# A change to a kernel

A Trainium2 kernel in Tile. Each change is traced through the code before it is run; then its result is given, and at the end why.

## The inputs

From the reference program:

~~~python
D_MODEL = 1024
BATCH = 1
SEQ = 512
DEPTH = 1
HEAD_DIM = 128
DSA_HEADS = 4
MOBA_HEADS = 4
IDX_HEADS = 8
IDX_DIM = 64
DSA_TOPK_MAX = 256
MOBA_BLOCK = 256
MOBA_TOPK = 3
D_FF = -(-8 * D_MODEL // 768) * 256
ROPE_THETA = 10000.0
EPS = 1e-6
NEG = -1e30
DSA_Q_BLOCK = 128
MOBA_Q_BLOCK = 32
DSA_W = DSA_HEADS * HEAD_DIM
MOBA_W = MOBA_HEADS * HEAD_DIM
IN_SIZES = (DSA_W, DSA_W, DSA_W, IDX_HEADS * IDX_DIM, IDX_DIM, IDX_HEADS,
            MOBA_W, MOBA_W, MOBA_W, D_MODEL, D_MODEL)
IN_W = sum(IN_SIZES)
N_MOD = 6
kernel_name = "hybrid_dsa_moba_gated_block"
_drawn_inputs = setup_inputs
def setup_inputs(seed: int = 0) -> dict:
    key = jax.random.key(seed)
    ks = jax.random.split(key, 16)
    f32 = jnp.float32
    def w(k, shape, fan_in):
        return jax.random.normal(k, shape, f32) * fan_in ** -0.5
    def gain(k, shape):
        return 1.0 + 0.02 * jax.random.normal(k, shape, f32)
    return {
        "x": jax.random.normal(ks[0], (BATCH, SEQ, D_MODEL), f32),
        "c": jax.random.normal(ks[1], (BATCH, D_MODEL), f32),
        "w_mod": w(ks[2], (DEPTH, D_MODEL, N_MOD * D_MODEL), D_MODEL),
        "b_mod": 0.02 * jax.random.normal(ks[3], (DEPTH, N_MOD * D_MODEL), f32),
        "g_mix_norm": gain(ks[4], (DEPTH, D_MODEL)),
        "g_ffn_norm": gain(ks[5], (DEPTH, D_MODEL)),
        "w_in": w(ks[6], (DEPTH, D_MODEL, IN_W), D_MODEL),
        "g_q_dsa": gain(ks[7], (DEPTH, HEAD_DIM)),
        "g_k_dsa": gain(ks[8], (DEPTH, HEAD_DIM)),
        "g_q_moba": gain(ks[9], (DEPTH, HEAD_DIM)),
        "g_k_moba": gain(ks[10], (DEPTH, HEAD_DIM)),
        "w_br_dsa": w(ks[11], (DEPTH, DSA_W, D_MODEL), DSA_W),
        "w_br_moba": w(ks[12], (DEPTH, MOBA_W, D_MODEL), MOBA_W),
        "w_out": w(ks[13], (DEPTH, D_MODEL, D_MODEL), D_MODEL),
        "w_gate_up": w(ks[14], (DEPTH, D_MODEL, 2 * D_FF), D_MODEL),
        "w_down": w(ks[15], (DEPTH, D_FF, D_MODEL), D_FF),
    }
def setup_inputs(seed=0):
    import zlib
    import numpy as np
    out = dict(_drawn_inputs(seed))
    spreads = {}
    factors = {'g_mix_norm': 7.535,
     'g_ffn_norm': 4.032,
     'g_q_dsa': 8.0,
     'g_k_dsa': 8.0,
     'g_q_moba': 8.0,
     'g_k_moba': 8.0}
    for name, (base, spread) in spreads.items():
        noise = np.random.default_rng([zlib.crc32(name.encode()), seed]).standard_normal(out[name].shape)
        drawn = base * np.exp(spread * noise) if base else spread * noise
        out[name] = __import__('jax').numpy.asarray(drawn.astype(out[name].dtype))
    for name, factor in factors.items():
        out[name] = (out[name] * factor).astype(out[name].dtype)
    return out
~~~

## The kernel

This version passes the check below. Parts that the changes do not touch are left out, as marked.

~~~python
from contextlib import ExitStack
import numpy as np
import concourse.bass as bass
import concourse.tile as tile
from concourse import mybir
from concourse.masks import make_identity
from concourse._compat import with_exitstack
F32 = mybir.dt.float32
F32R = mybir.dt.float32r
AF = mybir.ActivationFunctionType
ALU = mybir.AluOpType
AX = mybir.AxisListType
P = 128
S = 512
D = 1024
NT = S // P
NK = D // P
HD = 128
NH = 4
IH = 8
ID = 64
TOPK = 128
DFF = 2816
NF = DFF // P
EPS = 1e-6
NEG = -1e30
LOW = -3e38
SCALE = float(np.float32(HD) ** np.float32(-0.5))
IDX_SCALE = (IH ** -0.5) * (ID ** -0.5)
# ... lines 30 to 35 stand in the diff
def layer(ctx, tc, x, vecs, w_mod, w_in, g_q_dsa, g_k_dsa, g_q_moba, g_k_moba,
          w_br_dsa, w_br_moba, w_out, w_gate_up, w_down, cosh, sinh, cosi, sini, out):
    nc = tc.nc
    PS = bass.MemoryType.PSUM
    cp = ctx.enter_context(tc.tile_pool(name="cp", bufs=1))
    reg = ctx.enter_context(tc.tile_pool(name="reg", bufs=1))
    wp = ctx.enter_context(tc.tile_pool(name="wp", bufs=3))
    sm = ctx.enter_context(tc.tile_pool(name="sm", bufs=2))
    pp = ctx.enter_context(tc.tile_pool(name="pp", bufs=1, space=PS))
    NB = {"H": 4, "O": 4, "K": 4, "V": 2, "g": 16, "gu": 2, "s": 3, "pT": 2, "cg": 2}
    uid = [0]
    last_dma = [None]
    def t(tag, shape, dt=F32):
        uid[0] += 1
        return reg.tile(shape, dt, name=f"{tag}_{uid[0]}", tag=tag, bufs=NB[tag])
    def small(shape, dt=F32, bufs=4, tag=None):
        uid[0] += 1
        tag = tag or "m" + "_".join(str(v) for v in shape)
        return sm.tile(shape, dt, name=f"{tag}_{uid[0]}", tag=tag, bufs=bufs)
    NPB = {"acc": 4, "s": 2, "tr": 1, "pv": 1}
    def ps(tag, shape=(P, 512), dt=F32):
        uid[0] += 1
        return pp.tile(list(shape), dt, name=f"ps{tag}_{uid[0]}", tag="ps" + tag, bufs=NPB[tag])
    def split(hi, lo, src):
        nc.scalar.copy(hi, src)
        nc.vector.tensor_tensor(out=lo, in0=src, in1=hi.bitcast(F32), op=ALU.subtract)
    def mm3(acc, lh, ll, rh, rl, first, last):
        nc.tensor.matmul(acc, lh, rh, start=first, stop=False)
        nc.tensor.matmul(acc, lh, rl, start=False, stop=False)
        nc.tensor.matmul(acc, ll, rh, start=False, stop=last)
    def wchunk(parts, nk, width, hl=None, pri=True, eng=None):
        uid[0] += 1
        def body():
            st = wp.tile([P, nk, width], F32, name=f"st_{uid[0]}", tag="st")
            o = 0
            for src in parts:
                n = src.shape[1]
                last_dma[0] = nc.sync.dma_start(st[:, :, o:o + n], src.rearrange("(k p) n -> p k n", p=P))
                o += n
            if hl is None:
                h = wp.tile([P, nk, width], F32R, name=f"wh_{uid[0]}", tag="wh")
                l = wp.tile([P, nk, width], F32R, name=f"wl_{uid[0]}", tag="wl")
            else:
                h, l = hl
            nc.scalar.copy(h, st)
            (eng or nc.vector).tensor_tensor(out=l, in0=st, in1=h.bitcast(F32), op=ALU.subtract)
            return h, l
        if pri:
            with tc.high_priority():
                return body()
        return body()
    rows = t("pT", [72, P])
    nc.sync.dma_start(rows, vecs)
    wmv = w_mod.rearrange("(k p) n -> p k n", p=P)
    xv = x.rearrange("o (t p) d -> p (o t) d", p=P)
    def load_strip(k):
        strip = t("K", [P, 2, NK, P])
        for m in (1, 0):
            nc.sync.dma_start(strip[:, m], wmv[:, :, m * D + k * P:m * D + (k + 1) * P])
        return strip
    strips = [load_strip(0), load_strip(1)]
    xa = [t("O", [P, 2, D]) for _ in range(2)]
    for i in range(NT):
        nc.sync.dma_start(xa[i // 2][:, i % 2, :], xv[:, i, :])
    eye = t("pT", [P, P])
    one = cp.tile([P, 1], F32, name="one")
    mhalf = cp.tile([P, 4], F32, name="mhalf")
    cmask = cp.tile([P, S], F32, name="cmask")
    identr = cp.tile([P, P], F32R, name="identr")
    ident = identr.bitcast(F32)
    cols = cp.tile([P, 72], F32, name="cols")
    cs = cp.tile([P, NK], F32, name="cs")
    gmix, gffn, bm = cols[:, 8:16], cols[:, 16:24], cols[:, 24:72]
    bm1 = cp.tile([P, NK], F32, name="bm1")
    mcol = cp.tile([P, 48], F32, name="mcol")
    acol = cp.tile([P, 2, NK], F32, name="acol")
    ssx = cp.tile([P, NT], F32, name="ssx")
    Hh = [t("H", [P, 4, S], F32R) for _ in range(2)]
    Hl = [t("H", [P, 4, S], F32R) for _ in range(2)]
    def hk(k, a=0, b=S):
        return Hh[k // 4][:, k % 4, a:b], Hl[k // 4][:, k % 4, a:b]
    def rstd_of(ss, n, width):
        r = small([P, width])
        nc.gpsimd.tensor_scalar(r, ss, 1.0 / n, EPS, op0=ALU.mult, op1=ALU.add)
        nc.gpsimd.tensor_tensor(out=r, in0=r, in1=mhalf[:, :width], op=ALU.pow)
        return r
# ... lines 122 to 125 left out
    def first_group(k, wh, wl, between):
        hh, hl = hk(k)
        sls = [slice(i * P, (i + 1) * P) for i in range(NT)]
        for accs, ws, n, tiles in ((acc_k, slice(0, 512), 512, range(NT)),
                                   (acc_ia, slice(512, 832), N_IA, range(1, NT))):
            for i in tiles:
                nc.tensor.matmul(accs[i][:, :n], hh[:, sls[i]], wh[:, 0, ws], start=k == 0, stop=False)
                nc.tensor.matmul(accs[i][:, :n], hh[:, sls[i]], wl[:, 0, ws], start=False, stop=False)
            between()
            between = lambda: None
            for i in tiles:
                nc.tensor.matmul(accs[i][:, :n], hl[:, sls[i]], wh[:, 0, ws], start=False, stop=k == NK - 1)
    engines = {mybir.EngineType.PE, mybir.EngineType.Activation, mybir.EngineType.DVE, mybir.EngineType.Pool}
    with tc.manual_schedule(engines=engines):
        make_identity(nc, eye)
        nc.vector.memset(one, 1.0)
        nc.vector.memset(mhalf, -0.5)
        nc.vector.tensor_copy(identr, eye)
        pr = ps("tr", (P, 72))
        nc.tensor.transpose(pr, rows, ident[:72, :72])
        nc.vector.tensor_copy(cols, pr)
        nc.scalar.activation(cs, cols[:, 0:8], AF.Silu)
        nc.vector.tensor_scalar(bm1, bm[:, 8:16], 1.0, None, op0=ALU.add)
        nc.gpsimd.memset(cmask, 0.0)
        nc.gpsimd.affine_select(out=cmask, in_=cmask, pattern=[[-1, S]], compare_op=ALU.is_ge, fill=NEG,
                                base=S - P, channel_multiplier=1)
        pc = ps("tr", (P, 2))
        for m in (1, 0):
            for j in range(NK):
                nc.tensor.matmul(pc[:, m:m + 1], strips[0][:, m, j, :], cs[:, j:j + 1], start=j == 0,
                                 stop=j == NK - 1)
        junk = t("V", [P, D])
        xnT = [t("O", [P, 4, S]) for _ in range(2)]
        tags = ["tr", "pv", "s", "s"] + ["acc"] * 4
        sums = [None] * NK
        def add_up(k, j0, j1):
            if j0 == 0:
                sums[k] = t("gu", [P, 2, P])
            for j in range(j0, j1):
                for m in (1, 0):
                    dst = sums[k][:, m, :]
                    if j == 0:
                        nc.vector.tensor_scalar(dst, strips[k][:, m, 0, :], cs[:, 0:1], None, op0=ALU.mult)
                    else:
                        nc.vector.scalar_tensor_tensor(dst, strips[k][:, m, j, :], cs[:, j:j + 1], dst,
                                                       op0=ALU.mult, op1=ALU.add)
        shift_scale(0, pc)
        xps = [ps(g) for g in tags]
        for i in range(NT):
            xi = xa[i // 2][:, i % 2, :]
            nc.scalar.activation(junk, xi, AF.Square, accum_out=ssx[:, i:i + 1])
            r = rstd_of(ssx[:, i:i + 1], D, 1)
            nc.vector.tensor_scalar(xi, xi, r, None, op0=ALU.mult)
            for k in range(NK):
                nc.tensor.transpose(xps[k][:, i * P:(i + 1) * P], xi[:, k * P:(k + 1) * P], ident)
            add_up(1, 2 * i, 2 * i + 2)
        def modulate(k, src, eng):
            hf = t("s", [P, S])
            nc.scalar.activation(hf, src, AF.Identity, bias=mcol[:, k:k + 1], scale=acol[:, 0, k:k + 1])
            hh, hl = hk(k)
            nc.scalar.copy(hh, hf)
            eng.tensor_tensor(out=hl, in0=hf, in1=hh.bitcast(F32), op=ALU.subtract)
        def load_first(k):
            return wchunk([w_in[k * P:(k + 1) * P, C_KA:C_KA + 512], w_in[k * P:(k + 1) * P, C_QI:C_QI + N_IA]],
                          1, 832, pri=False, eng=nc.gpsimd)
        ws = [load_first(0)]
        strips.append(load_strip(2))
        for k in (4, 5):
            nc.vector.tensor_copy(xnT[1][:, k - 4, :], xps[k])
        modulate(0, xps[0], nc.vector)
        for k in (6, 7, 1, 2, 3):
            nc.scalar.copy(xnT[k // 4][:, k % 4, :], xps[k])
        acc_k = [ps("acc") for _ in range(NT)]
        acc_ia = [None] + [ps("pv"), ps("s"), ps("s")]
        for k in range(1, NK):
            ws.append(load_first(k))
            if k + 2 < NK:
                strips.append(load_strip(k + 2))
            pc = ps("tr", (P, 2))
            if k > 1:
                add_up(k, 2, NK)
            def sum_up():
                for m in (1, 0):
                    nc.tensor.matmul(pc[:, m:m + 1], sums[k][:, m, :], one, start=True, stop=True)
            first_group(k - 1, *ws[k - 1], sum_up)
            if k + 1 < NK:
                add_up(k + 1, 0, 2)
# ... lines 213 to 261 stand in the diff
    nc.gpsimd.dma_start(csi[:, 0], cosi.rearrange("(t p) d -> p t d", p=P))
# ... lines 263 to 343 stand in the diff
        cg = t("cg", [P, NT, HD])
        sg = t("cg", [P, NT, HD])
        hd = HD // 2
        gv = gb.rearrange("p (o d) -> p o d", o=1)
        nc.gpsimd.tensor_tensor(out=cg, in0=cosd, in1=gv.to_broadcast([P, NT, HD]), op=ALU.mult)
        nc.gpsimd.tensor_tensor(out=sg[:, :, 0:hd], in0=sind[:, :, 0:hd],
                                in1=gv[:, :, hd:].to_broadcast([P, NT, hd]), op=ALU.mult)
# ... lines 351 to 423 stand in the diff
            pg = ps("tr")
            for j in range(4):
                nc.tensor.matmul(pg[:, j * P:(j + 1) * P],
                                 mcol[:, j0 + half * 4 + j:j0 + half * 4 + j + 1].to_broadcast([P, P]), ident,
                                 start=True, stop=True)
            g = t("gu", [P, 512])
# ... lines 430 to 456 stand in the diff
                wh, wl = wchunk([wb[k2 * 256:(k2 + 1) * 256, half * 512:half * 512 + 512]], 2, 512)
                for kk in range(2):
                    k = 2 * k2 + kk
                    for f in range(4):
                        fs = slice(f * P, (f + 1) * P)
# ... lines 462 to 472 stand in the diff
    x1 = [t("V", [P, 2, D]) for _ in range(2)]
    for i in range(NT):
        nc.gpsimd.dma_start(x1[i // 2][:, i % 2, :], xv[:, i, :])
    def mk(k, i):
        sl = slice(i * P, (i + 1) * P)
        return Mh[k // 4][:, k % 4, sl], Ml[k // 4][:, k % 4, sl]
    def residual(acc, gt, i, half):
        hs = slice(half * 512, half * 512 + 512)
        tmp = t("s", [P, 512])
        nc.vector.tensor_tensor(out=tmp, in0=acc, in1=gt[half], op=ALU.mult)
        xs = x1[i // 2][:, i % 2, hs]
        nc.vector.tensor_tensor(out=xs, in0=xs, in1=tmp, op=ALU.add)
        return xs
    accs = [ps("acc") for _ in range(NT)]
    for k2 in range(NK // 2):
        wh, wl = wchunk([w_out[k2 * 256:(k2 + 1) * 256, 0:512]], 2, 512)
        for kk in range(2):
            k = 2 * k2 + kk
            for i in range(NT):
                mh, ml = mk(k, i)
                mm3(accs[i], mh, ml, wh[:, kk], wl[:, kk], k == 0, k == NK - 1)
    for i in range(NT):
        residual(accs[i], gtm, i, 0)
    wo = []
    for k in range(NK):
        hl = t("g", [P, 1, 512], F32R), t("g", [P, 1, 512], F32R)
        wo.append(wchunk([w_out[k * P:(k + 1) * P, 512:1024]], 1, 512, hl, pri=False))
    Gh = [t("H", [P, 4, S], F32R) for _ in range(2)]
    Gl = [t("H", [P, 4, S], F32R) for _ in range(2)]
    ss2 = cp.tile([P, NT, 2], F32, name="ss2")
    for i in range(NT):
        acc = ps("acc")
        for k in range(NK):
            mh, ml = mk(k, i)
            h, l = wo[k]
            mm3(acc, mh, ml, h[:, 0], l[:, 0], k == 0, k == NK - 1)
        residual(acc, gtm, i, 1)
        xr = x1[i // 2][:, i % 2, :]
        for half in range(2):
            junk = t("pT", [P, 512])
            nc.scalar.activation(junk, xr[:, half * 512:half * 512 + 512], AF.Square,
                                 accum_out=ss2[:, i, half:half + 1])
        sst = small([P, 1], tag="sst")
        nc.vector.tensor_tensor(out=sst, in0=ss2[:, i, 0:1], in1=ss2[:, i, 1:2], op=ALU.add)
        r = rstd_of(sst, D, 1)
        for half in range(2):
            xn = t("s", [P, 512])
            nc.vector.tensor_scalar(xn, xr[:, half * 512:half * 512 + 512], r, None, op0=ALU.mult)
            pt = ps("tr", (P, 4, P))
            for j in range(4):
                nc.tensor.transpose(pt[:, j, :], xn[:, j * P:(j + 1) * P], ident)
            hf = t("pT", [P, 4, P])
            for j in range(4):
                k = half * 4 + j
                nc.scalar.activation(hf[:, j, :], pt[:, j, :], AF.Identity, bias=mcol[:, 24 + k:25 + k],
# ... lines 528 to 534 stand in the diff
        accs = [ps(a) for a in tg]
        cg, cu = gi * 256, DFF + gi * 256
        def src(k0, n):
            rs = slice(k0 * P, (k0 + n) * P)
            return [w_gate_up[rs, cg:cg + 256], w_gate_up[rs, cu:cu + 256]]
        if gi == 0:
            w0 = []
            for k2 in range(NK // 2):
                w = t("O", [P, 2, 2, 512], F32R)
                w0.append(wchunk(src(2 * k2, 2), 2, 512, (w[:, 0], w[:, 1]), pri=False))
            for part in range(2):
                sl = slice(part * 256, part * 256 + 256)
                for k in range(NK):
                    for f in range(4):
                        fs = slice(f * P, (f + 1) * P)
                        mm3(accs[f][:, sl], w0[k // 2][0][:, k % 2, fs], w0[k // 2][1][:, k % 2, fs],
                            Gh[k // 4][:, k % 4, sl], Gl[k // 4][:, k % 4, sl], k == 0, k == NK - 1)
        else:
            for k2 in range(NK // 2):
                wh, wl = wchunk(src(2 * k2, 2), 2, 512)
                for kk in range(2):
                    k = 2 * k2 + kk
                    for f in range(4):
                        fs = slice(f * P, (f + 1) * P)
                        mm3(accs[f], wh[:, kk, fs], wl[:, kk, fs], Gh[k // 4][:, k % 4, :], Gl[k // 4][:, k % 4, :],
                            k == 0, k == NK - 1)
        if gi < 4:
            dst = [(t("g", [P, S], F32R), t("g", [P, S], F32R)) for _ in range(2)]
        else:
            b = t("K" if gi < 8 else "O", [P, 4, S], F32R)
            dst = [(b[:, 0, :], b[:, 1, :]), (b[:, 2, :], b[:, 3, :])]
        for f in range(2):
            sg = t("s", [P, S])
            nc.scalar.activation(sg, accs[f], AF.Silu)
# ... lines 569 to 574 stand in the diff
        hs = slice(half * 512, half * 512 + 512)
        for k2 in range(NF // 2):
            wh, wl = wchunk([w_down[k2 * 256:(k2 + 1) * 256, hs]], 2, 512)
            order = [(kk, i) for kk in range(2) for i in range(NT)]
            if k2 == NF // 2 - 1:
                order = [(kk, i) for i in range(NT) for kk in range(2)]
            for kk, i in order:
                k = 2 * k2 + kk
                sl = slice(i * P, (i + 1) * P)
                mm3(accs[i], act[k][0][:, sl], act[k][1][:, sl], wh[:, kk], wl[:, kk], k == 0, k == NF - 1)
        for i in range(NT):
            xs = residual(accs[i], gtf, i, half)
            nc.sync.dma_start(out.rearrange("o (t p) d -> p (o t) d", p=P)[:, i, hs], xs)
_INS = ["x", "vecs", "w_mod", "w_in", "g_q_dsa", "g_k_dsa", "g_q_moba",
        "g_k_moba", "w_br_dsa", "w_br_moba", "w_out", "w_gate_up", "w_down"]
_OUTS = [((1, S, D), "float32")]
def _rope(dim):
    inv = (10000.0 ** (-np.arange(0, dim, 2) / dim)).astype(np.float32)
    ang = np.arange(S, dtype=np.float32)[:, None] * inv[None, :]
    cos, sin = np.cos(ang), np.sin(ang)
    return (np.ascontiguousarray(np.concatenate([cos, cos], 1), dtype=np.float32),
            np.ascontiguousarray(np.concatenate([-sin, sin], 1), dtype=np.float32))
def kernel(**inputs):
    import concourse.bacc as _bacc
    from concourse.bass_utils import run_bass_kernel_spmd as _run
    nc = _bacc.Bacc("TRN2", target_bir_lowering=False, num_devices=1)
    arrays, args = {}, []
    feeds = []
    inputs["vecs"] = np.concatenate([np.asarray(inputs[n]).reshape(-1, P)
                                     for n in ("c", "g_mix_norm", "g_ffn_norm", "b_mod")])
    for name in _INS:
        a = np.ascontiguousarray(inputs[name])
        if name.startswith("w_"):
            a = a.reshape(a.shape[1:])
        feeds.append((name, a))
    for name, a in zip(("cosh", "sinh", "cosi", "sini"), _rope(HD) + _rope(ID)):
        feeds.append((name, a))
    for name, a in feeds:
        arrays[f"in_{name}_dram"] = a
        args.append(nc.dram_tensor(f"in_{name}_dram", a.shape, mybir.dt.from_np(a.dtype), kind="ExternalInput").ap())
    for i, (shape, dtype) in enumerate(_OUTS):
        dt = mybir.dt.from_np(np.dtype(dtype))
        args.append(nc.dram_tensor(f"out_{i}_dram", shape, dt, kind="ExternalOutput").ap())
# ... lines 618 to 622 left out
~~~

## The check

Each version is built for the chip and then run in the instruction-level simulator with its race detector on. The run must end, and the outputs must be finite and agree with the reference within bounds. A version can fail by a data race, a semaphore race, a deadlock, NaN or inf, wrong values, a read of memory that it has not written, or a refusal by the build. The simulator fills memory that was never written with NaN and refuses most reads of bytes that still belong to an earlier tile. Tile gives a tile its slot at its first write; tiles of one tag take their slots in the order in which the code first writes them, while other ready work may be reordered; a deadlock over slots is found when the kernel is built.

## Change 1, to the kernel above

~~~diff
--- before.py
+++ after.py
@@ -30,6 +30,7 @@
 C_QA, C_KA, C_VA, C_QI = 0, 512, 1024, 1536
 C_QB, C_KB, C_VB, C_GA, C_GB = 2120, 2632, 3144, 3656, 4680
 C_KI = 1856
+TOPK_STEP = (0, 3, 2, 2)
 N_IA = 320
 N_IB = 264
 @with_exitstack
@@ -213,49 +214,64 @@
             shift_scale(k, pc)
             modulate(k, xnT[k // 4][:, k % 4, :], nc.gpsimd)
         first_group(NK - 1, *ws[NK - 1], lambda: None)
-    def proj(col, n, accs, tiles=range(NT), mods=None):
-        for k2 in range(NK // 2):
-            wh, wl = wchunk([w_in[k2 * 256:(k2 + 1) * 256, col:col + n]], 2, n)
-            if mods is not None:
-                mod_step(mods + k2, last_dma[0])
-            for kk in range(2):
-                k = 2 * k2 + kk
-                hh, hl = hk(k)
-                for i in tiles:
-                    sl = slice(i * P, (i + 1) * P)
-                    mm3(accs[i][:, :n], hh[:, sl], hl[:, sl], wh[:, kk], wl[:, kk], k == 0, k == NK - 1)
-    mod_acc = {}
-    def mod_step(step, after):
-        half, k = divmod(step, NK)
-        base = 2 * D + half * 2048
-        if k == 0:
-            mod_acc[half] = t("O", [P, 2048])
-        acc = mod_acc[half]
-        ld = t("O", [P, 2048])
-        with tc.issue_after(after.ins):
-            nc.sync.dma_start(ld, w_mod[k * P:(k + 1) * P, base:base + 2048])
-        with tc.high_priority():
-            if k == 0:
-                nc.vector.tensor_scalar(acc, ld, cs[:, 0:1], None, op0=ALU.mult)
-            else:
-                nc.vector.scalar_tensor_tensor(acc, ld, cs[:, k:k + 1], acc, op0=ALU.mult, op1=ALU.add)
-        if k == NK - 1:
-            pc = ps("tr", (P, 16))
-            for j in range(16):
-                nc.tensor.matmul(pc[:, j:j + 1], acc[:, j * P:(j + 1) * P], one, start=True, stop=True)
-            j0 = 16 + half * 16
-            nc.vector.tensor_tensor(out=mcol[:, j0:j0 + 16], in0=pc, in1=bm[:, j0:j0 + 16], op=ALU.add)
-            if half:
-                nc.vector.tensor_scalar(acol[:, 1, :], mcol[:, 32:40], 1.0, None, op0=ALU.add)
-                nc.vector.tensor_tensor(out=acol[:, 1, :], in0=acol[:, 1, :], in1=gffn, op=ALU.mult)
-    def evac(accs):
-        raws = []
-        for i in range(NT):
-            raw = t("g", [P, NH, HD])
-            nc.scalar.copy(raw, accs[i].rearrange("p (h d) -> p h d", h=NH))
-            raws.append(raw)
-        return raws
-    raw_ka = evac(acc_k)
+    tasks = []
+    ready = set()
+    def step():
+        for g in list(tasks):
+            try:
+                next(g)
+            except StopIteration:
+                tasks.remove(g)
+    def wait(*flags):
+        while not all(f in ready for f in flags):
+            yield
+    def group(srcs, n, accs_of, mm, order, done):
+        accs = {}
+        nk = 2 * len(srcs)
+        chunks = []
+        for c, src in enumerate(srcs):
+            def unit(w, ks, js, last, c=c):
+                if not accs:
+                    accs.update(accs_of())
+                for a, b in ([(k, j) for j in js for k in ks] if last else [(k, j) for k in ks for j in js]):
+                    mm(accs[b], w[0][:, a], w[1][:, a], 2 * c + a, b, c == 0 and a == 0, 2 * c + a == nk - 1)
+                    if last and a == ks[-1]:
+                        done(b, accs[b])
+            last = c == len(srcs) - 1
+            h = (len(order) + 1) // 2
+            parts = [((0, 1), order[:h]), ((0, 1), order[h:])] if last else [((0,), order), ((1,), order)]
+            units = [lambda w, p=p, unit=unit, last=last: unit(w, p[0], p[1], last) for p in parts]
+            chunks.append((lambda src=src, n=n: wchunk(src, 2, n, pri=False), units))
+        return chunks
+    def drive(chunks, ahead=2, held=None):
+        ws = dict(held or {})
+        def load(c):
+            if c < len(chunks) and c not in ws:
+                ws[c] = chunks[c][0]()
+        for c in range(ahead):
+            load(c)
+        for c, (_, units) in enumerate(chunks):
+            for u, unit in enumerate(units):
+                unit(ws[c])
+                if u == 0:
+                    load(c + ahead)
+                step()
+            del ws[c]
+    def win(k2, col, n):
+        return [w_in[k2 * 256:(k2 + 1) * 256, col:col + n]]
+    def tok_mm(n):
+        def mm(acc, wh, wl, k, i, first, last):
+            hh, hl = hk(k)
+            sl = slice(i * P, (i + 1) * P)
+            mm3(acc[:, :n], hh[:, sl], hl[:, sl], wh, wl, first, last)
+        return mm
+    def feat_mm(rhs):
+        def mm(acc, wh, wl, k, f, first, last):
+            fs = slice(f * P, (f + 1) * P)
+            mm3(acc, wh[:, fs], wl[:, fs], *rhs(k), first, last)
+        return mm
+    def four(tag="acc"):
+        return lambda: {i: ps(tag) for i in range(4)}
     cosd = t("g", [P, NT, HD])
     sind = t("g", [P, NT, HD])
     csi = t("g", [P, 2, NT, ID])
@@ -263,81 +279,6 @@
     nc.gpsimd.dma_start(csi[:, 1], sini.rearrange("(t p) d -> p t d", p=P))
     nc.gpsimd.dma_start(cosd, cosh.rearrange("(t p) d -> p t d", p=P))
     nc.gpsimd.dma_start(sind, sinh.rearrange("(t p) d -> p t d", p=P))
-    qraw = [None]
-    for i in range(1, NT):
-        q = t("g", [P, 512])
-        nc.scalar.copy(q[:, 0:N_IA], acc_ia[i][:, :N_IA])
-        qraw.append(q)
-    acc_ib = [ps("acc") for _ in range(NT)]
-    proj(C_KI, N_IB, acc_ib)
-    kraw = t("g", [P, NT, 72])
-    for i in range(NT):
-        if i:
-            nc.scalar.copy(qraw[i][:, N_IA:], acc_ib[i][:, 0:192])
-        nc.scalar.copy(kraw[:, i, :], acc_ib[i][:, 192:264])
-    def rot(u, src, sin, heads, d, sin2=None):
-        hd = d // 2
-        nc.vector.tensor_tensor(out=u[:, :, 0:hd], in0=src[:, :, hd:d], in1=sin[:, :, 0:hd], op=ALU.mult)
-        nc.vector.tensor_tensor(out=u[:, :, hd:d], in0=src[:, :, 0:hd], in1=sin[:, :, hd:d], op=ALU.mult)
-    wi = cp.tile([P, NT, IH], F32, name="wi")
-    nc.vector.tensor_scalar(wi, kraw[:, :, 64:72], IDX_SCALE, None, op0=ALU.mult)
-    ku = t("gu", [P, NT, ID])
-    rot(ku, kraw[:, :, 0:ID], csi[:, 1], NT, ID)
-    kr = kraw[:, :, 0:ID]
-    nc.vector.tensor_tensor(out=kr, in0=kr, in1=csi[:, 0], op=ALU.mult)
-    nc.vector.tensor_tensor(out=kr, in0=kr, in1=ku, op=ALU.add)
-    kkh = t("g", [P, NT, 2, ID], F32R)
-    kkl = t("g", [P, NT, 2, ID], F32R)
-    for j in range(2):
-        nc.scalar.copy(kkh[:, :, j, :], kr)
-        nc.vector.tensor_tensor(out=kkl[:, :, j, :], in0=kr, in1=kkh[:, :, j, :].bitcast(F32), op=ALU.subtract)
-    kT = []
-    for src in (kkh, kkl):
-        pt = ps("tr", (P, NT, P), F32R)
-        for i in range(NT):
-            nc.tensor.transpose(pt[:, i, :], src[:, i].rearrange("p a d -> p (a d)"), identr)
-        dst = t("g", [P, S], F32R)
-        nc.scalar.copy(dst, pt.rearrange("p a d -> p (a d)").bitcast(F32))
-        kT.append(dst)
-    qiT = [None]
-    for i in range(1, NT):
-        qv = qraw[i].rearrange("p (h d) -> p h d", h=IH)
-        u = t("gu", [P, IH, ID])
-        rot(u, qv, csi[:, 1, i:i + 1, :].to_broadcast([P, IH, ID]), IH, ID)
-        nc.vector.tensor_tensor(out=qv, in0=qv, in1=csi[:, 0, i:i + 1, :].to_broadcast([P, IH, ID]), op=ALU.mult)
-        nc.vector.tensor_tensor(out=qv, in0=qv, in1=u, op=ALU.add)
-        pair = []
-        for hf in range(2):
-            ql = t("g", [P, 4, 2, ID], F32R)
-            split(ql[:, :, 0, :], ql[:, :, 1, :], qv[:, 4 * hf:4 * hf + 4, :])
-            pt = ps("tr", (P, 4, P), F32R)
-            for h in range(4):
-                nc.tensor.transpose(pt[:, h, :], ql[:, h].rearrange("p a d -> p (a d)"), identr)
-            dst = t("g", [P, 4, P], F32R)
-            nc.scalar.copy(dst, pt.bitcast(F32))
-            pair.append(dst)
-        qiT.append(pair)
-    bias = [cmask[:, 3 * P:]]
-    for i in range(1, NT):
-        w = (i + 1) * P
-        sc = cp.tile([P, w], F32, name=f"score{i}")
-        for h in range(IH):
-            lg = ps("s")
-            nc.tensor.matmul(lg[:, :w], qiT[i][h // 4][:, h % 4, :], kT[0][:, :w], start=True, stop=False)
-            nc.tensor.matmul(lg[:, :w], qiT[i][h // 4][:, h % 4, :], kT[1][:, :w], start=False, stop=True)
-            rl = t("s", [P, w])
-            nc.scalar.activation(rl, lg[:, :w], AF.Relu)
-            if h == 0:
-                nc.vector.tensor_scalar(sc, rl, wi[:, i, 0:1], None, op0=ALU.mult)
-            else:
-                nc.vector.scalar_tensor_tensor(sc, rl, wi[:, i, h:h + 1], sc, op0=ALU.mult, op1=ALU.add)
-        nc.vector.tensor_tensor(out=sc[:, i * P:], in0=sc[:, i * P:], in1=cmask[:, 3 * P:], op=ALU.add)
-        for rnd in range(TOPK // 8):
-            m8 = small([P, 8])
-            nc.vector.max(m8, sc)
-            nc.vector.match_replace(sc, m8, sc, LOW)
-        nc.vector.tensor_scalar(sc, sc, -2e38, NEG, op0=ALU.is_gt, op1=ALU.mult)
-        bias.append(sc)
     def gain_tables(g):
         gb = small([P, HD], bufs=1, tag="gain")
         nc.gpsimd.dma_start(gb, g.partition_broadcast(P))
@@ -351,73 +292,221 @@
         nc.gpsimd.tensor_tensor(out=sg[:, :, hd:], in0=sind[:, :, hd:],
                                 in1=gv[:, :, 0:hd].to_broadcast([P, NT, hd]), op=ALU.mult)
         return cg, sg
-    junk = cp.tile([P, HD], F32, name="junk")
-    def qk_post(raws, g):
-        cg, sg = gain_tables(g)
-        dst = t("K", [P, NH, S])
-        for i in range(NT):
-            raw = raws[i]
-            ss = small([P, NH])
-            for h in range(NH):
-                nc.scalar.activation(junk, raw[:, h, :], AF.Square, accum_out=ss[:, h:h + 1])
-            r = rstd_of(ss, HD, NH)
-            u = t("gu", [P, NH, HD])
-            rot(u, raw, sg[:, i:i + 1, :].to_broadcast([P, NH, HD]), NH, HD)
-            nc.vector.tensor_tensor(out=raw, in0=raw, in1=cg[:, i:i + 1, :].to_broadcast([P, NH, HD]), op=ALU.mult)
-            nc.vector.tensor_tensor(out=raw, in0=raw, in1=u, op=ALU.add)
-            nc.vector.tensor_tensor(out=raw, in0=raw, in1=r.unsqueeze(2).to_broadcast([P, NH, HD]), op=ALU.mult)
-            pt = ps("tr", (P, NH, P))
-            for h in range(NH):
-                nc.tensor.transpose(pt[:, h, :], raw[:, h, :], ident)
-            nc.scalar.copy(dst[:, :, i * P:(i + 1) * P], pt)
-        return dst
-    def v_post(accs):
-        v = t("V", [P, NT, 512])
-        for i in range(NT):
-            nc.scalar.copy(v[:, i, :], accs[i])
-        return v
-    def attention(qT, kTt, v, masks):
-        oh = t("O", [P, NH, S], F32R)
-        ol = t("O", [P, NH, S], F32R)
-        for i in range(NT):
+    def rope(src, cos, sin, heads, d):
+        u = t("gu", [P, heads, d])
+        hd = d // 2
+        nc.vector.tensor_tensor(out=u[:, :, 0:hd], in0=src[:, :, hd:d], in1=sin[:, :, 0:hd], op=ALU.mult)
+        nc.vector.tensor_tensor(out=u[:, :, hd:d], in0=src[:, :, 0:hd], in1=sin[:, :, hd:d], op=ALU.mult)
+        nc.vector.tensor_tensor(out=src, in0=src, in1=cos, op=ALU.mult)
+        nc.vector.tensor_tensor(out=src, in0=src, in1=u, op=ALU.add)
+    sqj = cp.tile([P, HD], F32, name="sqj")
+    posts = []
+    tabs = {}
+    qk = {}
+    def post(name, g, i, raw):
+        if i == 0:
+            tabs[name] = gain_tables(g)
+            qk[name] = t("K", [P, NH, S])
+        cg, sg = tabs[name]
+        ss = small([P, NH])
+        for h in range(NH):
+            nc.scalar.activation(sqj, raw[:, h, :], AF.Square, accum_out=ss[:, h:h + 1])
+        r = rstd_of(ss, HD, NH)
+        rope(raw, cg[:, i:i + 1, :].to_broadcast([P, NH, HD]), sg[:, i:i + 1, :].to_broadcast([P, NH, HD]), NH, HD)
+        yield
+        for h in range(NH):
+            nc.scalar.activation(raw[:, h, :], raw[:, h, :], AF.Copy, scale=r[:, h:h + 1])
+        yield
+        pt = ps("tr", (P, NH, P))
+        for h in range(NH):
+            nc.tensor.transpose(pt[:, h, :], raw[:, h, :], ident)
+        nc.scalar.copy(qk[name][:, :, i * P:(i + 1) * P], pt)
+        if i == NT - 1:
+            ready.add(name)
+    def run_posts():
+        live = []
+        while "posts" not in ready:
+            if posts and len(live) < 2:
+                live.append(posts.pop(0))
+            for g in list(live):
+                try:
+                    next(g)
+                except StopIteration:
+                    live.remove(g)
+            yield
+    def raw_done(name, g):
+        def done(i, acc):
+            raw = t("g", [P, NH, HD])
+            nc.scalar.copy(raw, acc.rearrange("p (h d) -> p h d", h=NH))
+            posts.append(post(name, g, i, raw))
+        return done
+    vals = {}
+    def v_done(name):
+        def done(i, acc):
+            if i == 0:
+                vals[name] = t("V", [P, NT, 512])
+            nc.scalar.copy(vals[name][:, i, :], acc)
+            if i == NT - 1:
+                ready.add(name)
+        return done
+    bias = {0: cmask[:, 3 * P:]}
+    qraw = {}
+    idx = {}
+    def ib_done(i, acc):
+        if i == 0:
+            idx["k"] = t("g", [P, NT, 72])
+        else:
+            nc.scalar.copy(qraw[i][:, N_IA:], acc[:, 0:192])
+        nc.scalar.copy(idx["k"][:, i, :], acc[:, 192:264])
+        if i == NT - 1:
+            ready.add("idx")
+    wi = cp.tile([P, NT, IH], F32, name="wi")
+    def index_task():
+        yield from wait("idx")
+        kraw = idx["k"]
+        kr = kraw[:, :, 0:ID]
+        nc.vector.tensor_scalar(wi, kraw[:, :, 64:72], IDX_SCALE, None, op0=ALU.mult)
+        rope(kr, csi[:, 0], csi[:, 1], NT, ID)
+        kk2 = [t("g", [P, NT, 2, ID], F32R) for _ in range(2)]
+        for j in range(2):
+            split(kk2[0][:, :, j, :], kk2[1][:, :, j, :], kr)
+        qv = {i: qraw[i].rearrange("p (h d) -> p h d", h=IH) for i in range(1, NT)}
+        def q_rope(i):
+            rope(qv[i], csi[:, 0, i:i + 1, :].to_broadcast([P, IH, ID]),
+                 csi[:, 1, i:i + 1, :].to_broadcast([P, IH, ID]), IH, ID)
+        ql = {}
+        def q_split(i):
+            ql[i] = [t("g", [P, 4, 2, ID], F32R) for _ in range(2)]
+            for hf in range(2):
+                split(ql[i][hf][:, :, 0, :], ql[i][hf][:, :, 1, :], qv[i][:, 4 * hf:4 * hf + 4, :])
+        qT = {}
+        def flip(src, n):
+            pt = ps("tr", (P, n, P), F32R)
+            for h in range(n):
+                nc.tensor.transpose(pt[:, h, :], src[:, h].rearrange("p a d -> p (a d)"), identr)
+            dst = t("g", [P, n, P], F32R)
+            nc.scalar.copy(dst, pt.bitcast(F32))
+            return dst
+        q_rope(1)
+        yield
+        kT = [flip(src, NT).rearrange("p a b -> p (a b)") for src in kk2]
+        q_split(1)
+        q_rope(2)
+        yield
+        for i in range(1, NT):
+            qT[i] = [flip(src, 4) for src in ql[i]]
+            if i + 1 < NT:
+                q_split(i + 1)
+            if i + 2 < NT:
+                q_rope(i + 2)
+            yield
             w = (i + 1) * P
-            sl = slice(i * P, (i + 1) * P)
-            for h in range(NH):
+            sc = cp.tile([P, w], F32, name=f"score{i}")
+            for h in range(IH):
+                lg = ps("s")
+                nc.tensor.matmul(lg[:, :w], qT[i][h // 4][:, h % 4, :], kT[0][:, :w], start=True, stop=False)
+                nc.tensor.matmul(lg[:, :w], qT[i][h // 4][:, h % 4, :], kT[1][:, :w], start=False, stop=True)
+                rl = t("s", [P, w])
+                nc.scalar.activation(rl, lg[:, :w], AF.Relu)
+                if h == 0:
+                    nc.vector.tensor_scalar(sc, rl, wi[:, i, 0:1], None, op0=ALU.mult)
+                else:
+                    nc.vector.scalar_tensor_tensor(sc, rl, wi[:, i, h:h + 1], sc, op0=ALU.mult, op1=ALU.add)
+                if h % 2:
+                    yield
+            nc.vector.tensor_tensor(out=sc[:, i * P:], in0=sc[:, i * P:], in1=cmask[:, 3 * P:], op=ALU.add)
+            bias[i] = sc
+            ready.add(f"score{i}")
+    def topk_task():
+        for i in range(1, NT):
+            yield from wait(f"score{i}")
+            sc = bias[i]
+            for rnd in range(TOPK // 8):
+                m8 = small([P, 8])
+                nc.vector.max(m8, sc)
+                nc.vector.match_replace(sc, m8, sc, LOW)
+                if rnd % TOPK_STEP[i] == TOPK_STEP[i] - 1:
+                    yield
+            nc.vector.tensor_scalar(sc, sc, -2e38, NEG, op0=ALU.is_gt, op1=ALU.mult)
+            ready.add(f"bias{i}")
+        ready.add("topk")
+    outs = {}
+    def attention_task():
+        queue = []
+        for br, need in ((0, ("qa", "ka", "va")), (1, ("qb", "kb", "vb"))):
+            for i in range(NT):
+                for h in range(NH):
+                    more = () if br or not i else (f"bias{i}",)
+                    queue.append((br, i, h, need + more))
+        stage1, stage2 = None, None
+        while queue or stage1 or stage2:
+            if stage2:
+                br, i, h, pT = stage2
+                sl = slice(i * P, (i + 1) * P)
+                v = vals["vb" if br else "va"]
+                o_ps = ps("pv", (P, P))
+                for j in range(i + 1):
+                    nc.tensor.matmul(o_ps, v[:, j, h * HD:(h + 1) * HD], pT[:, j * P:(j + 1) * P],
+                                     start=(j == 0), stop=(j == i))
+                split(outs[br][0][:, h, sl], outs[br][1][:, h, sl], o_ps)
+                if i == NT - 1 and h == NH - 1:
+                    ready.add(f"attn{br}")
+                stage2 = None
+            if stage1:
+                br, i, h, p = stage1
+                w = (i + 1) * P
+                pt = ps("tr")
+                for j in range(i + 1):
+                    nc.tensor.transpose(pt[:, j * P:(j + 1) * P], p[:, j * P:(j + 1) * P], ident)
+                pT = t("pT", [P, S])
+                nc.scalar.copy(pT[:, :w], pt[:, :w])
+                stage2 = (br, i, h, pT)
+                stage1 = None
+            if queue and all(f in ready for f in queue[0][3]):
+                br, i, h, _ = queue.pop(0)
+                if i == 0 and h == 0:
+                    outs[br] = [t("O", [P, NH, S], F32R) for _ in range(2)]
+                w = (i + 1) * P
+                sl = slice(i * P, (i + 1) * P)
+                q, k = (qk["qb"], qk["kb"]) if br else (qk["qa"], qk["ka"])
+                mask = cmask[:, (NT - 1 - i) * P:] if br else bias[i]
                 s_ps = ps("s")
-                nc.tensor.matmul(s_ps[:, :w], qT[:, h, sl], kTt[:, h, :w], start=True, stop=True)
+                nc.tensor.matmul(s_ps[:, :w], q[:, h, sl], k[:, h, :w], start=True, stop=True)
                 p = t("s", [P, S])
                 st = small([P, 4], tag="att")
                 mx, nm, z, rz = (st[:, q:q + 1] for q in range(4))
-                nc.vector.tensor_tensor_reduce(out=p[:, :w], in0=s_ps[:, :w], in1=masks[i], op0=ALU.add,
+                nc.vector.tensor_tensor_reduce(out=p[:, :w], in0=s_ps[:, :w], in1=mask, op0=ALU.add,
                                                op1=ALU.max, scale=1.0, scalar=LOW, accum_out=mx)
                 nc.vector.tensor_scalar(nm, mx, -SCALE, None, op0=ALU.mult)
                 nc.scalar.activation(p[:, :w], p[:, :w], AF.Exp, bias=nm, scale=SCALE, accum_out=z)
                 nc.vector.reciprocal(rz, z)
                 nc.vector.tensor_scalar(p[:, :w], p[:, :w], rz, None, op0=ALU.mult)
-                pt = ps("tr")
-                for j in range(i + 1):
-                    nc.tensor.transpose(pt[:, j * P:(j + 1) * P], p[:, j * P:(j + 1) * P], ident)
-                pT = t("pT", [P, S])
-                nc.scalar.copy(pT[:, :w], pt[:, :w])
-                o_ps = ps("pv", (P, P))
-                for j in range(i + 1):
-                    nc.tensor.matmul(o_ps, v[:, j, h * HD:(h + 1) * HD], pT[:, j * P:(j + 1) * P],
-                                     start=(j == 0), stop=(j == i))
-                split(oh[:, h, sl], ol[:, h, sl], o_ps)
-        return oh, ol
-    kaT = qk_post(raw_ka, g_k_dsa)
-    def group(col, mods=None):
-        accs = [ps("acc") for _ in range(NT)]
-        proj(col, 512, accs, mods=mods)
-        return accs
-    qaT = qk_post(evac(group(C_QA, 0)), g_q_dsa)
-    va = v_post(group(C_VA, 4))
-    oa = attention(qaT, kaT, va, bias)
-    qbT = qk_post(evac(group(C_QB, 8)), g_q_moba)
-    kbT = qk_post(evac(group(C_KB, 12)), g_k_moba)
-    vb = v_post(group(C_VB))
-    cm = [cmask[:, (NT - 1 - i) * P:] for i in range(NT)]
-    ob = attention(qbT, kbT, vb, cm)
+                stage1 = (br, i, h, p)
+            yield
+    def mod_columns(col0, width, tag, pace):
+        acc = t(tag, [P, width])
+        for k in range(NK):
+            ld = t(tag, [P, width])
+            with tc.issue_after(last_dma[0].ins):
+                nc.sync.dma_start(ld, w_mod[k * P:(k + 1) * P, col0:col0 + width])
+            for _ in range(pace):
+                yield
+            if k == 0:
+                nc.vector.tensor_scalar(acc, ld, cs[:, 0:1], None, op0=ALU.mult)
+            else:
+                nc.vector.scalar_tensor_tensor(acc, ld, cs[:, k:k + 1], acc, op0=ALU.mult, op1=ALU.add)
+        yield
+        n = width // P
+        pc = ps("tr", (P, n))
+        for j in range(n):
+            nc.tensor.matmul(pc[:, j:j + 1], acc[:, j * P:(j + 1) * P], one, start=True, stop=True)
+        j0 = col0 // P
+        nc.vector.tensor_tensor(out=mcol[:, j0:j0 + n], in0=pc, in1=bm[:, j0:j0 + n], op=ALU.add)
+    def mod_task():
+        yield from mod_columns(2 * D, 1536, "O", 2)
+        yield from mod_columns(2 * D + 1536, 1536, "O", 2)
+        nc.vector.tensor_scalar(acol[:, 1, :], mcol[:, 32:40], 1.0, None, op0=ALU.add)
+        nc.vector.tensor_tensor(out=acol[:, 1, :], in0=acol[:, 1, :], in1=gffn, op=ALU.mult)
     def gate_rows(j0):
         tiles = []
         for half in range(2):
@@ -430,27 +519,36 @@
             nc.scalar.copy(g, pg)
             tiles.append(g)
         return tiles
-    gates = []
-    for col in (C_GA, C_GB):
-        gl = []
+    gates = {}
+    def gate_done(j0):
+        def done(f, acc):
+            gates[j0 + f] = t("g", [P, S])
+            nc.scalar.copy(gates[j0 + f], acc)
+        return done
+    chunks = group([win(k2, C_KI, N_IB) for k2 in range(4)], N_IB, four(), tok_mm(N_IB), [0, 1, 2, 3], ib_done)
+    for col, done in ((C_QA, raw_done("qa", g_q_dsa)), (C_VA, v_done("va")), (C_QB, raw_done("qb", g_q_moba)),
+                      (C_KB, raw_done("kb", g_k_moba)), (C_VB, v_done("vb"))):
+        chunks += group([win(k2, col, 512) for k2 in range(4)], 512, four(), tok_mm(512), [0, 1, 2, 3], done)
+    for b, col in enumerate((C_GA, C_GB)):
         for half in range(2):
-            accs = [ps("acc") for _ in range(4)]
-            for k2 in range(NK // 2):
-                wh, wl = wchunk([w_in[k2 * 256:(k2 + 1) * 256, col + half * 512:col + half * 512 + 512]], 2, 512)
-                for kk in range(2):
-                    k = 2 * k2 + kk
-                    hh, hl = hk(k)
-                    for f in range(4):
-                        fs = slice(f * P, (f + 1) * P)
-                        mm3(accs[f], wh[:, kk, fs], wl[:, kk, fs], hh, hl, k == 0, k == NK - 1)
-            for f in range(4):
-                g = t("g", [P, S])
-                nc.scalar.copy(g, accs[f])
-                gl.append(g)
-        gates.append(gl)
+            chunks += group([win(k2, col + half * 512, 512) for k2 in range(4)], 512, four(), feat_mm(hk),
+                            [0, 1, 2, 3], gate_done(8 * b + 4 * half))
+    with tc.manual_schedule(engines=engines):
+        kd = raw_done("ka", g_k_dsa)
+        for i in range(NT):
+            kd(i, acc_k[i])
+            if i:
+                qraw[i] = t("g", [P, 512])
+                nc.scalar.copy(qraw[i][:, 0:N_IA], acc_ia[i][:, :N_IA])
+        tasks += [index_task(), topk_task(), attention_task(), run_posts(), mod_task()]
+        drive(chunks)
+        while not {"attn0", "attn1"} <= ready:
+            step()
+        ready.add("posts")
     Mh = [t("K", [P, 4, S], F32R) for _ in range(2)]
     Ml = [t("K", [P, 4, S], F32R) for _ in range(2)]
-    for br, (wb, (oh, ol)) in enumerate(((w_br_dsa, oa), (w_br_moba, ob))):
+    for br, wb in enumerate((w_br_dsa, w_br_moba)):
+        oh, ol = outs[br]
         for half in range(2):
             accs = [ps("acc") for _ in range(4)]
             for k2 in range(2):
@@ -462,11 +560,11 @@
                         mm3(accs[f], wh[:, kk, fs], wl[:, kk, fs], oh[:, k, :], ol[:, k, :], k == 0, k == 3)
             for f in range(4):
                 j = half * 4 + f
-                g = gates[br][j]
+                g = gates[8 * br + j]
                 nc.scalar.activation(g, g, AF.Sigmoid)
                 nc.vector.tensor_tensor(out=g, in0=accs[f], in1=g, op=ALU.mult)
                 if br:
-                    ga = gates[0][j]
+                    ga = gates[j]
                     nc.vector.tensor_tensor(out=ga, in0=ga, in1=g, op=ALU.add)
                     split(Mh[half][:, f, :], Ml[half][:, f, :], ga)
     gtm = gate_rows(16)
@@ -528,7 +626,6 @@
                                      scale=acol[:, 1, k:k + 1])
             sl = slice(i * P, (i + 1) * P)
             split(Gh[half][:, :, sl], Gl[half][:, :, sl], hf)
-    gtf = gate_rows(40)
     act = []
     for gi in range(NF // 2):
         tg = ["acc"] * 4 if gi % 2 == 0 else ["s", "s", "tr", "pv"]
@@ -569,6 +666,9 @@
             nc.vector.tensor_tensor(out=sg, in0=accs[2 + f], in1=sg, op=ALU.mult)
             split(dst[f][0], dst[f][1], sg)
             act.append(dst[f])
+    for _ in mod_columns(5 * D, D, "O", 0):
+        pass
+    gtf = gate_rows(40)
     for half in range(2):
         tg = ["s", "s", "tr", "pv"] if half == 0 else ["acc"] * 4
         accs = [ps(a) for a in tg]
~~~

### Trace

1. The hunks in order.
 - Adds `TOPK_STEP`.
 - Removes `proj`, `mod_step` and `evac`. Adds `step`, `group`, `drive`, `tok_mm`, `feat_mm` and `four` (tags st/wh/wl, PSUM acc).
 - Removes the straight-line index code, replaced by generators.
 - Removes `qk_post`, `v_post` and `attention`. Adds `rope`, `post`, `run_posts`, `index_task`, `topk_task`, `attention_task`, `mod_columns` and `mod_task` (tags g, gu, K, V, O, s, pT, cg; PSUM tr, s, pv).
 - Gates become a dict of 16 g tiles, driven inside `manual_schedule`.
 - The branch loop reads `outs[br]` and `gates[8 * br + j]`.
 - `gtf = gate_rows(40)` moves from before the FFN to after the gate/up loop, behind `mod_columns(5 * D, D, "O", 0)`.

2. Chunk driver. There are 4 chunks for index, 20 for QA, VA, QB, KB and VB, and 16 for gates, which makes 40 chunks and 80 units with one `step()` each. For c=0 the loads 0 and 1 exist. Unit 0 runs, load 2 is issued, then unit 1 runs. Three chunks are live against `wp` bufs=3, and load c+2 takes the slot of c-1, whose readers all come earlier. For c=39, load 41 is rejected by `c < len(chunks)`. Start is `c == 0 and a == 0` with c local to the group; on the last chunk k runs (0,1) per j, so stop falls at 2·3+1=7 and then `done` copies. Each accumulator is started once and closed once.

3. Are the g slots (16) enough in the manual block? The tables csi, cosd and sind take 3, four ka raws and three qraw bring it to 10. The ka posts end at steps 3, 4, 6 and 7. idx["k"] arrives in unit 7. Step 8 adds kk2 (2), and step 9 adds kT (2) while kk2 frees. At step 15 the load is 3 tables, kT 2, ql[2] 2, q3 and 2 qa raws, which is 10, plus a few transient tiles. The first gate is written in unit 55; by then cosd and sind saw their last read at step 39 and the kb raws end by step 45. All 16 gates then fit.

4. Flags and order. va is ready at step 24 and qa at 21. topk for i=1 starts at step 15 and yields after rounds 2, 5, 8, 11 and 14, so bias1 is ready at step 20. bias2 is ready at 28 and bias3 at 36. Attention items for i=0..3 start at steps 24, 28, 32 and 36, and topk stands ahead of attention in `tasks`, so bias3 is set in time. vb is ready at 48, branch 1 runs from 48 to 65, and 80 steps are available. `next(g)` over `list(tasks)` survives removal.

5. Could the generator expression `for q in range(4)` clobber the tensor q? It has its own scope, and the matmul using q precedes it. `r[:, h:h + 1]` as a ScalarE scale is a legal [P,1] pointer operand. The cg tag (2 slots) is rewritten at steps 15, 31 and 39, each after the previous name's posts have finished reading it.

6. O slots (4) in the manual block. `mod_columns` holds acc and one ld. From the first branch-0 split, at step 26, outs[0] adds 2, giving 4. The first `mod_columns` takes 17 yields and the second ends near step 35. outs[1] is first written after step 48, so acc and ld are gone by then. Each ld k+1 waits only for the vector op of k, which was traced before it. This region closes.

7. The final `mod_columns(5 * D, D, "O", 0)`. Which O tiles are live there? In the gate/up loop, `NF // 2` is 11. gi 0-3 use 4 g tiles each (16), gi 4-7 use K (4), and gi 8, 9 and 10 execute `b = t("K" if gi < 8 else "O", [P, 4, S], F32R)`. That is three O tiles. Their slices go into `act`, as act[16] to act[21], and are read by `mm3(accs[i], act[k][0][:, sl], ...)` in both halves of the w_down loop, which follows. NB["O"] is 4 and the diff leaves it alone. One slot remains.

8. By hand for k=0: `ld = t(tag, ...)` is first written by its DMA and takes slot 4. Then `nc.vector.tensor_scalar(acc, ld, cs[:, 0:1], ...)` is the first write of acc and needs a fifth slot while ld is still its input. ld cannot be released before this instruction reads it. acc must therefore wait for one of the three act tiles.

9. This part stands outside `manual_schedule`, so could ready w_down matmuls run first and free an act tile? Half 0 uses `tg = ["s", "s", "tr", "pv"]`, so accs[2] has PSUM tag tr with NPB 1. In code order the tr tiles are `pc = ps("tr", (P, n))` in mod_columns, two `pg = ps("tr")` in gate_rows, and then accs[2]. First writes of one tag keep code order, so accs[2] cannot be written before pc. pc's matmul reads acc. accs[2] must read act[16..21] before those tiles release.

10. The cycle: acc waits for an O slot, the O slot waits for half 0's matmuls on accs[2], accs[2] waits for the tr turn behind pc, and pc waits for acc. Half 1 on the acc banks cannot help, because a tile releases only after all its readers, accs[2] included.

11. Could w0 or outs matter, or could ld be written later? w0's four O tiles have no reader after gi=0 and outs ended with the branch loop, so the count is already the smallest: 3+2=5 against 4. The first version took gtf columns from `mod_step` early, with O free of act tiles, so no such demand existed.

12. Remaining places. gu has two slots for gtf after gtm's last read in residual(half 1), which fits. K takes four qk tiles, then Mh/Ml after attention. V takes va and vb, then x1. mcol columns 16..39 come from two pieces of 12 (16-27 and 28-39), before gate_rows(16) and the bias reads 24..31; columns 40-47 come from the late piece. The values would be right if the late piece could run.

13. Weighing: the manual block closes on slots and flags. The late mod_columns asks for a fifth O tile with no release reachable, on any order of the free work. The forecast is a slot deadlock, found when the kernel is built.

Verdict before the run: it deadlocks (chance of passing: 4 in 100).

### Result

The version deadlocked.

~~~text
DeadlockException: Deadlock detected!
Tile wh_892_6067 (needed by I-6069, InstTensorCopy from kernel.py::81) is waiting for a slot of tag 'wh' of pool 'wp' (bufs=3); all of that tag's slots are held by wh_889_5977, wh_890_6007, wh_891_6037.
Tile st_895_6155 (needed by I-6156, InstDMACopy from kernel.py::74) is waiting for a slot of tag 'st' of pool 'wp' (bufs=3); all of that tag's slots are held by st_892_6065, st_893_6095, st_894_6125.
Tile O_871_5922 (needed by I-5925, InstTensorScalarPtr from kernel.py::495) is waiting for a slot of tag 'O' of pool 'reg' (bufs=4); all of that tag's slots are held by O_846_5633, O_857_5772, O_868_5911, O_872_5923.
If the tiles on a line above must be live at the same time, raise bufs= for their tag or give some of them another tag.
  line 718, in kernel: with tile.TileContext(nc) as tc:
~~~

## Trying a fix

Steps 7 to 10 found it. `O_871_5922` is `acc`; `O_872_5923` is `ld`; `O_846_5633`, `O_857_5772` and `O_868_5911` are the act tiles of step 7. The `wh_892_6067` and `st_895_6155` lines are w_down chunks queued behind it. The columns need another tag.

~~~diff
--- before.py
+++ after.py
@@ -667,5 +667,5 @@
             split(dst[f][0], dst[f][1], sg)
             act.append(dst[f])
-    for _ in mod_columns(5 * D, D, "O", 0):
+    for _ in mod_columns(5 * D, D, "H", 0):
         pass
     gtf = gate_rows(40)
~~~

The four H slots hold Gh and Gl, whose last readers are the gate/up matmuls of gi 10. None of those depends on the late columns, so acc and ld get slots, pc can close and accs[2] follows. An H slot has 8 KiB per partition and the new tiles need 4 KiB, so space does not grow. The weight tiles queue in code order. What remains is a wrong value or race that the build failure hid in the rewritten block. Chance of passing: 88 in 100.

The patched version passed the check.

The run confirms that the cycle is gone, and that the rewritten block hid no race or wrong value that the check sees; the patched version was not run on a chip. The patch cures the fault. It leaves the late column loads no overlap with the gate/up matmuls before `gi` 10, since every `H` slot is held into that group.

## Why change 1 failed

Tiles of one tag that are live together must fit its `NB` count, and an instruction's input and first-written output are live together. That follows from the stated slot rules and `NB`. Before the change, `mod_step` summed these columns during the projections, before any act tile took an O slot, and `gtf` was built ahead of the gate/up loop.

On a chip. The build stops while the instructions are being ordered, so no program exists and nothing reaches a chip.

The trace in hindsight. The forecast of the trace was right, and by the real cause. Step 8 decided it: acc "needs a fifth slot while ld is still its input". Steps 9 and 10 showed why w_down cannot free one; the message does not name that leg. The recounts of the deciding numbers hold: 11 groups and three O tiles, act[16] to act[21]. The result settles the O count of steps 7 and 8. Step 3 counts one table too many at step 15: `csi` has its last read in `q_rope(3)`, at step 10. The tiles that it names are then nine, and its conclusion stands. The trace did not foresee the blocked `wh` and `st` loads, which are consequences. The conclusion of steps 3 to 6, that the manual block closes, is supported by the patched version, which passed with that code unchanged.

To carry over. When a change moves a helper that borrows slots of a shared tag, count the long-lived tiles of that tag at its new place, plus the helper's input and output together. Then check whether the work that would free a slot waits on the helper, through its data or through the slot order of another tag, as here through the single-slot PSUM tag `tr`.
